# Two-layer trunk with state-space, retention, attention and gated feed-forward branches

A Trainium2 kernel in raw Bass, and a series of changes to it. Each change is traced through the code, then its result is given.

Each engine runs its own program over `DEPTH` = 2 layers while the activations `x` stay in SBUF. SP streams weight slabs into `RAW` = 2 slots of `raw`; `hi` on the Scalar engine copies a slab into `wh`, `lo` on Pool writes the remainder into `wl`, and PE multiplies from these `RING` = 4 slots. The semaphores `s_raw`, `s_hi`, `s_lo` and `s_mm` order that chain, and `s_ev` counts the PSUM tiles that the Scalar and Vector engines have evacuated. Two head slabs are prepared before the layer loop, slab 0's remainder on Pool and slab 1's on the Vector engine, counted by `s_lo0`. Each layer prepares the next layer's head slabs as slabs `N_SLABS` and `N_SLABS + 1`, and `layer_end` drains the engines between layers.

## The inputs

The reference program's inputs, by name, type and shape:

~~~text
x: float32 [1, 512, 1024]
norm1_g: float32 [2, 1024]
w_in: float32 [2, 1024, 6656]
ssm_lambda_re: float32 [2, 32, 64]
ssm_lambda_im: float32 [2, 32, 64]
ssm_log_dt: float32 [2, 32]
ssm_b_re: float32 [2, 32, 64, 16]
ssm_b_im: float32 [2, 32, 64, 16]
ssm_c_re: float32 [2, 32, 16, 64]
ssm_c_im: float32 [2, 32, 16, 64]
ssm_d: float32 [2, 512]
ssm_w_glu: float32 [2, 512, 512]
ret_gn_g: float32 [2, 512]
attn_qn_g: float32 [2, 64]
attn_kn_g: float32 [2, 64]
w_br_ssm: float32 [2, 512, 1024]
w_br_ret: float32 [2, 512, 1024]
w_br_att: float32 [2, 512, 1024]
w_o: float32 [2, 1024, 1024]
norm2_g: float32 [2, 1024]
ffn_w_up: float32 [2, 1024, 5632]
ffn_conv_w: float32 [2, 3, 5632]
ffn_conv_b: float32 [2, 5632]
ffn_w_down: float32 [2, 2816, 1024]
~~~

## The kernel

This version passes the check below. Parts that the changes do not touch are left out, as marked.

~~~python
from contextlib import ExitStack
import numpy as np
import concourse.bass as bass
from concourse import mybir
F32 = mybir.dt.float32
F32R = mybir.dt.float32r
ALU = mybir.AluOpType
ACT = mybir.ActivationFunctionType
AX_X = mybir.AxisListType.X
P = 128
EPS = 1e-6
MASKED = -1e30
DEPTH = 2
D = 1024
L = 512
DK = D // P
SSM_W = 512
SSM_H = 16
SSM_P = 64
ST = SSM_W // SSM_H * SSM_P // P
CH = 2 * SSM_H
RH = 4
RQ = 64
AH = 8
AD = 64
FH = 2816
FT = FH // P
TT = L // P
SLAB = 1024
RAW = 2
RING = 4
N_PROJ = 28
SEGS = (8, 8, FT - 16)
STREAM = []
def _stream(kind, n, kt, mt):
    first = len(STREAM)
    STREAM.extend([(kind, kt, mt)] * n)
    return first
S_PROJ = _stream("proj", N_PROJ, DK, 1)
S_GS = _stream("gate", DK, DK, 1)
S_GLU = _stream("glu", 4, 4, 1)
S_GR = _stream("gate", 4, DK, 1)
S_BS = _stream("branch", 4, 4, 2)
S_BR = _stream("branch", 2, 4, 2)
S_GR2 = _stream("gate", 4, DK, 1)
S_BR2 = _stream("branch", 2, 4, 2)
S_A = len(STREAM)
# ... lines 48 to 50 left out
S_O = _stream("residual", DK, DK, 1)
S_UP0 = _stream("up", 2 * SEGS[0], DK, 1)
S_UP1 = _stream("up", 2 * SEGS[1], DK, 1)
S_DN0 = _stream("residual", DK, SEGS[0], 1)
S_UP2 = _stream("up", 2 * SEGS[2], DK, 1)
S_DN1 = _stream("residual", DK, SEGS[1], 1)
S_DN2 = _stream("residual", DK, SEGS[2], 1)
N_SLABS = len(STREAM)
HEAD = 2
AHEAD = RING - 1
assert N_SLABS % RING == 0 and N_SLABS % RAW == 0
P3 = list(range(S_GS, S_A))
def width(n):
    n %= N_SLABS
    return STREAM[n][1] * STREAM[n][2] * P
def tile_of(n):
    return sum(mt for _, _, mt in STREAM[:n])
OWNER = ["act" if kind in ("proj", "gate", "glu") else "dve" for kind, _, mt in STREAM for _ in range(mt)]
def evacuated(t):
    return OWNER[t], OWNER[:t + 1].count(OWNER[t])
T_O = tile_of(S_O)
# ... lines 72 to 83 left out
PAR, N_PAR = _columns([("g2", DK), ("gn", RH), ("qn", 1), ("kn", 1), ("d", 4), ("cw", 3 * 2 * FT), ("cb", 2 * FT)])
EARLY, N_EARLY = _columns([("g1", DK), ("lre", ST), ("lim", ST), ("ldt", ST)])
U0, QR, KR, VR, GR, QA, KA, VA = 0, 4, 6, 8, 12, 16, 20, 24
CHUNK = 256
LEVELS = 9
BASE = 32
DIAG = [sum(L - P * i for i in range(j)) for j in range(TT + 1)]
TRI = [P * i * (i + 1) // 2 for i in range(TT + 1)]
N_POINTS = 2 * (N_PROJ - 2)
# ... lines 93 to 122 left out
RING_FILLS = [s for p in range(N_POINTS + 2 * len(P3)) for s in point_steps(p)]
FILL = {(step, i): n for n, (step, i, _) in enumerate(RING_FILLS)}
# ... lines 125 to 127 left out
def hybrid_trunk(nc, xT, wslab, par, early, bblk, cblk, cst, outT):
    ctx = ExitStack()
    with ctx:
        def sb(name, shape, dt=F32):
            return ctx.enter_context(nc.sbuf_tensor(name, shape, dt))
        sems = []
        def sem(name):
            s = ctx.enter_context(nc.semaphore(name))
# ... lines 136 to 160 left out
        KB = 1024
# ... lines 162 to 211 left out
        pg = ctx.enter_context(nc.psum_tensor("ps_gemm", [P, 2, L], F32))
        pb = ctx.enter_context(nc.psum_tensor("ps_pair", [P, 2, L], F32))
        py = ctx.enter_context(nc.psum_tensor("ps_out", [P, L], F32))
        pr2 = ctx.enter_context(nc.psum_tensor("ps_ring", [P, 2, L], F32))
        po = ctx.enter_context(nc.psum_tensor("ps_out2", [P, L], F32))
        s_x = [ctx.enter_context(nc.semaphore(f"x_loaded{i}")) for i in range(4)]
        s_small = ctx.enter_context(nc.semaphore("small_consts_loaded"))
        s_tables = ctx.enter_context(nc.semaphore("tables_loaded"))
        s_early0 = ctx.enter_context(nc.semaphore("first_early_params"))
        s_dt0, s_th0, s_sc0 = [ctx.enter_context(nc.semaphore(n)) for n in ("first_exp", "first_theta", "first_sincos")]
        s_blk0 = ctx.enter_context(nc.semaphore("first_blocks"))
        s_raw0 = [ctx.enter_context(nc.semaphore(f"first_raw{i}")) for i in range(HEAD)]
        s_hi0, s_lo0 = [ctx.enter_context(nc.semaphore(n)) for n in ("first_w_hi", "first_w_lo")]
        s_store = ctx.enter_context(nc.semaphore("stored"))
        s_go = ctx.enter_context(nc.semaphore("layer_go"))
        s_ack = ctx.enter_context(nc.semaphore("layer_ack"))
        s_q0, s_s0 = [ctx.enter_context(nc.semaphore(n)) for n in ("first_sq", "first_ssum")]
# ... lines 229 to 267 left out
        ENGINES = 5
        def layer_end(eng):
            eng.drain().then_inc(s_end, 1)
            eng.wait_ge(s_go, 1)
            eng.drain().then_inc(s_ack, 1)
# ... lines 273 to 283 left out
        def _(sp):
            sp.dma_start(er[:, :], early[0, :, :]).then_inc(s_early0, 16)
            for i in range(4):
                k = slice(i * DK // 4, (i + 1) * DK // 4)
                sp.dma_start(x[:, k, :], xT[:, k, :]).then_inc(s_x[i], 16)
            sp.dma_start(consts[:, 0:small], cst[:, 0:small]).then_inc(s_small, 16)
            for n in range(HEAD):
                sp.dma_start(raw[:, n, :], wslab[n, :, :]).then_inc(s_raw0[n], 16)
            sp.dma_start(cw_[:, :, :, :], cblk[0, :, :, :, :]).then_inc(s_blk0, 16)
            sp.dma_start(bw[:, :, :, :], bblk[0, :, :, :, :]).then_inc(s_blk0, 16)
            sp.dma_start(consts[:, small:], cst[:, small:]).then_inc(s_tables, 16)
            sp.wait_ge(s_lo0, HEAD)
            with sp.Fori(0, DEPTH) as l:
                sp.dma_start(pr[:, :], par[l, :, :]).then_inc(s_par, 16)
                for n in range(HEAD, N_SLABS + HEAD):
                    if n >= HEAD + RAW:
                        sp.wait_ge(s_lo, n - RAW + 1 - HEAD)
                    sp.dma_start(raw[:, n % RAW, 0:width(n)], wslab[l * N_SLABS + n, :, 0:width(n)])\
                      .then_inc(s_raw[n % RAW], 16)
                    if n == S_UP0 + 6:
                        sp.wait_ge(s_mm, tile_of(S_UP0) + 1)
                        sp.dma_start(er[:, :], early[l + 1, :, :]).then_inc(s_early, 16)
                        sp.dma_start(cw_[:, :, :, :], cblk[l + 1, :, :, :, :]).then_inc(s_blk, 16)
                        sp.dma_start(bw[:, :, :, :], bblk[l + 1, :, :, :, :]).then_inc(s_blk, 16)
                sp.wait_ge(s_blk, 32)
                layer_end(sp)
            sp.dma_start(outT, x[:, :, :]).then_inc(s_store, 16)
            sp.wait_ge(s_store, 16)
        @block.gpsimd
        def _(pool):
            G = nc.gpsimd
            def lo(n, sem_hi=s_hi, sem_lo=s_lo, before=HEAD):
                w = width(n)
                pool.wait_ge(sem_hi, n + 1 - before)
                G.tensor_tensor(wl[:, n % RING, 0:w], raw[:, n % RAW, 0:w], wh[:, n % RING, 0:w].bitcast(F32),
                                ALU.subtract).then_inc(sem_lo, 1)
            def s5_back_products(s):
                b = s % 2
                C, S = [ph[:, b, i:i + 1, :].to_broadcast([P, 2 * L // CHUNK, CHUNK]) for i in range(2)]
# ... lines 323 to 326 left out
                G.tensor_tensor(stt[:, :, :].rearrange("p a t -> p (a t)").rearrange("p (a t) -> p a t", t=CHUNK), src, C, ALU.mult)
                G.tensor_tensor(pq[:, :, :].rearrange("p a t -> p (a t)").rearrange("p (a t) -> p a t", t=CHUNK), src, S, ALU.mult)
                pool.drain().then_inc(s_bk, 1)
            def s5_back_sums(s):
                G.tensor_tensor(stt[:, 0, :], stt[:, 0, :], pq[:, 1, :], ALU.subtract)
                G.tensor_tensor(stt[:, 1, :], stt[:, 1, :], pq[:, 0, :], ALU.add)
                pool.drain().then_inc(s_st, 1)
            for k in range(DK):
                pool.wait_ge(s_q0, k + 1)
                if k == 0:
                    G.tensor_copy(ssum[:, :], sq[:, 0, :])
                else:
                    G.tensor_tensor(ssum[:, :], ssum[:, :], sq[:, k % 2, :], ALU.add)
                pool.drain().then_inc(s_s0, 1)
            lo(0, s_hi0, s_lo0, 0)
            with pool.Fori(0, DEPTH) as l:
                lo(2)
                lo(3)
                for p in range(N_POINTS):
                    if p % 2 == 0:
                        lo(4 + p // 2)
                    if p >= 3 and p % 3 == 0 and p <= 3 * ST:
                        s5_back_products(p // 3 - 1)
                    if p >= 3 and p % 3 == 1 and p <= 3 * ST + 1:
                        s5_back_sums(p // 3 - 1)
                for n in range(4 + N_POINTS // 2, N_SLABS + HEAD):
                    lo(n)
                pool.wait_ge(s_end, ENGINES - 1)
                pool.drain()
# ... lines 356 to 362 left out
        def _(pe):
            T = nc.tensor
            def bank_is_free(t):
                if tile_before(t) is not None:
                    who, count = evacuated(tile_before(t))
                    pe.wait_ge(s_ev[who], count)
            def slab(n, rh, rl, point=lambda i: None):
                _, kt, mts = STREAM[n]
                pe.wait_ge(s_lo, n + 1 - HEAD)
                vh = wh[:, n % RING, 0:width(n)].rearrange("p (k c) -> p k c", k=kt)
                vl = wl[:, n % RING, 0:width(n)].rearrange("p (k c) -> p k c", k=kt)
# ... lines 374 to 388 left out
            def slab_pair(n, rh, rl, ready):
                if n >= HEAD:
                    pe.wait_ge(s_lo, n + 2 - HEAD)
                for m in range(2):
                    bank_is_free(tile_of(n) + m)
# ... lines 394 to 406 left out
            X = (tiles(xh), tiles(xl))
# ... lines 408 to 418 left out
            def s5_in(s):
                t, j = s // 4, s % 4
                r = slice(CH * j, CH * (j + 1))
                pe.wait_ge(s_ev["act"], t + 1)
                if s >= 1:
                    pe.wait_ge(s_rot, s)
# ... lines 425 to 451 left out
            def ring_steps(p):
                for step, i, _ in point_steps(p):
                    if step == "swap_r":
                        if i == 0:
                            pe.wait_ge(s_ev["act"], KR + 2)
                        mm = T.matmul(claim(step, i), r_swap, proj[:, QR + i, :], start=True, stop=True)
                    if step == "turn_vr":
                        if i == 0:
                            pe.wait_ge(s_ev["act"], VR + 4)
                        mm = transposes(claim(step, i), VR, i, centred=True)
                    if step == "score_r":
# ... lines 463 to 509 left out
            def proj_point(p):
                if p % 3 == 0 and p < 3 * ST:
                    s5_in(p // 3)
                if p % 3 == 2 and 5 <= p < 3 * ST + 3:
                    s5_out(p // 3 - 1)
                ring_steps(p)
                ret_out(p)
            def att_point(p):
                if p < 8 and p % 2 == 1:
                    i = p // 2
                    pe.wait_ge(s_kw, i + 1)
                    if i == 0:
                        pe.wait_ge(s_rot, ST)
                    if i >= 2:
                        pe.wait_ge(s_ax, 2 * (i - 2) + 2)
                    for q in range(TT):
                        mm = T.transpose(pb[:, i % 2, P * q:P * (q + 1)], kwide[:, i % 2, P * q:P * (q + 1)], ident)
                    mm.then_inc(s_kb, 1)
                v = p - HEAD0
                if 0 <= v < TT * AH:
                    h, q = v // TT, v % TT
                    r = slice(AD * (h % 2), AD * (h % 2) + AD)
                    if v % (2 * TT) == 0:
                        pe.wait_ge(s_ax, h + 2)
                    if v == 0:
                        pe.wait_ge(s_ax, 8)
                    if v >= 2:
                        pe.wait_ge(s_ex, v - 1)
                    T.matmul(pb[:, v % 2, 0:P * (q + 1)], proj[r, QA + h // 2, P * q:P * (q + 1)],
                             proj[r, KA + h // 2, 0:P * (q + 1)], start=True, stop=True).then_inc(s_sc_, 1)
                ring_steps(N_POINTS + p)
                if v >= 7 and (v - 7) % 4 == 0 and (v - 7) // 4 < AH:
                    h = (v - 7) // 4
                    b = AD * (h % 2)
                    pe.wait_ge(s_read["act"], reads_until(FILL["turn_p", TT * h + 3])[1])
                    if h % 2 == 0 and h >= 2:
                        pe.wait_ge(s_yal, h // 2)
                    if h == 0:
                        pe.wait_ge(s_yp, 4)
                        pe.wait_ge(s_va2, 4)
                    for j in range(TT):
                        mm = T.matmul(py[b:b + AD, P * j:L], proj[:, VA + j, AD * h:AD * (h + 1)], pt[:, j, P * j:L],
                                      start=(j == 0), stop=(j == TT - 1), tile_position=(0, b))
                    mm.then_inc(s_pv, 1)
# ... lines 554 to 558 left out
            pe.wait_ge(s_s0, DK)
            pe.wait_ge(s_lo0, HEAD)
            with pe.Fori(0, DEPTH) as l:
                norm_stat(0)
# ... lines 563 to 593 left out
                slab_pair(S_UP0, *X, s_xl[1])
                for n in range(S_UP0 + 2, N_SLABS):
                    if STREAM[n][0] == "up":
                        slab(n, *X)
                    else:
                        seg = 0 if n < S_UP2 else 1 if n < S_DN2 else 2
                        if n in (S_DN0, S_DN1, S_DN2):
                            pe.wait_ge(s_hl, sum(SEGS[:seg + 1]))
                        slab(n, [hh[:, seg % 2, k, :] for k in range(8)], [hl[:, seg % 2, k, :] for k in range(8)])
                layer_end(pe)
        @block.scalar
        def _(act):
            A = nc.scalar
            def hi(n):
                w = width(n)
                if n >= HEAD:
                    act.wait_ge(s_raw[n % RAW], 16 * ((n - HEAD) // RAW + 1))
                else:
                    act.wait_ge(s_raw0[n], 16)
                if n >= RING:
                    act.wait_ge(s_mm, tile_of(n - RING + 1))
                A.activation(wh[:, n % RING, 0:w], raw[:, n % RAW, 0:w], ACT.Copy).then_inc(s_hi if n >= HEAD else s_hi0, 1)
            def square_step(k, i):
                if k >= 2:
                    act.wait_ge(s_su[i], k - 1)
                A.activation(sq[:, k % 2, :], x[:, k, :], ACT.Square).then_inc(s_sq[i], 1)
            def norm(i):
                A.activation(nst[:, 2, :], ident[:, 0:TT], ACT.Sqrt)
                act.wait_ge(s_rc[i], 1)
                A.activation(nst[:, 1, :], nst[:, 0, :], ACT.Sqrt).then_inc(s_rt[i], 1)
                for k in range(DK):
                    act.wait_ge(s_xn[i], k + 1)
                    A.activation(xh[:, k, :], xn[:, k % 4, :], ACT.Copy).then_inc(s_xh[i], 1)
                    if i == 0 and k in (2, 5):
                        hi(2 + k // 5)
            def evac(t, dst, func=ACT.Copy, scale=1.0):
                act.wait_ge(s_mm, t + 1)
                return A.activation(dst, bank_of(t), func, scale=scale).then_inc(s_ev["act"], 1)
            def copy_transposed(bank, first, x):
                for i in range(TT):
                    A.activation(proj[:, first + i, P * (i ^ x):P * ((i ^ x) + 1)], bank[:, P * i:P * (i + 1)], ACT.Copy)
            def read_done():
                act.drain().then_inc(s_read["act"], 1)
            def proj_point(p):
                v = p - RET0
                if 5 <= v < 9:
                    copy_transposed(filled(act, "turn_vr", v - 5), VR, v - 5)
                    act.drain().then_inc(s_vc, 1)
                    read_done()
                g = v - 8
                for h in range(RH):
                    if g == 4 * h + 5:
                        act.wait_ge(s_o, h + 1)
                        A.activation(rsq[:, :], po[:, :], ACT.Square).then_inc(s_q2, 1)
                        if h >= 2:
                            act.wait_ge(s_yrl, h - 1)
                        A.activation(osb[:, h % 2, :], po[:, :], ACT.Copy, scale=prm("gn")[:, h:h + 1]).then_inc(s_oc, 1)
                        act.drain()
                    if g == 4 * h + 7:
                        act.wait_ge(s_r2, h + 1)
                        A.activation(rst[:, h % 2, 1, :], rst[:, h % 2, 0, :], ACT.Sqrt).then_inc(s_rr, 1)
                    if g == 4 * h + 9:
                        act.wait_ge(s_yr, h + 1)
                        A.activation(yrh[:, h, :], osb[:, h % 2, :], ACT.Copy).then_inc(s_yrh, 1)
                m = p - MSQ0
                if m >= 0 and m % 2 == 0 and m < 16:
                    i = m // 2
                    if i >= 2:
                        act.wait_ge(s_fill, FILL["msq", i - 2] + 1)
                    act.wait_ge(s_ev["act"], QA + i + 1)
                    A.activation(asq[:, i % 2, :], proj[:, QA + i, :], ACT.Square).then_inc(s_as, 1)
                if m == 18:
                    act.wait_ge(s_ar, 1)
                    A.activation(ams[:, 1, :, :, :], ams[:, 0, :, :, :], ACT.Sqrt).then_inc(s_at, 1)
            def att_point(p):
                if p < 8 and p % 2 == 0:
                    i = p // 2
                    if i >= 2:
                        act.wait_ge(s_kb, i - 1)
                    A.activation(kwide[:, i % 2, :].rearrange("p (q d) -> p q d", d=AD),
                                 ams[:, 1, 4 + i, :, :].rearrange("p q h -> p (q h)").unsqueeze(2).to_broadcast([P, 2 * TT, AD]),
                                 ACT.Copy).then_inc(s_kw, 1)
                if 5 <= p < 9:
                    copy_transposed(filled(act, "turn_va", p - 5), VA, p - 5)
                    act.drain().then_inc(s_va2, 1)
                    read_done()
                v = p - HEAD0 - 1
                if 0 <= v < TT * AH:
                    h, q = v // TT, v % TT
                    act.wait_ge(s_mx, v + 1)
                    if v >= 4:
                        act.wait_ge(s_fill, FILL["turn_p", v - 4] + 1)
                    A.activation(pp[:, TRI[q]:TRI[q + 1]], pb[:, v % 2, 0:P * (q + 1)], ACT.Exp, bias=ast[:, 1, v % 2:v % 2 + 1],
                                 scale=ams[:, 0, h // 2, q, h % 2:h % 2 + 1], accum_out=ast[:, 2, v % 2:v % 2 + 1]).then_inc(s_ex, 1)
                w = p - HEAD0 - 3
                if 0 <= w < TT * AH:
                    h, q = w // TT, w % TT
                    bank = filled(act, "turn_p", w)
                    if h >= 1:
                        act.wait_ge(s_pv, h)
                    A.activation(pt[:, 0:q + 1, P * q:P * (q + 1)], bank[:, 0:P * (q + 1)].rearrange("p (j c) -> p j c", c=P),
                                 ACT.Copy)
                    read_done()
                v = p - HEAD0
                if v >= 12 and (v - 12) % 8 == 0 and (v - 12) // 8 < 4:
                    t = (v - 12) // 8
                    act.wait_ge(s_pv, 2 * t + 2)
                    A.activation(yah[:, t, :], py[:, :], ACT.Copy).then_inc(s_yah, 1)
# ... lines 702 to 712 left out
            for k in range(DK):
# ... lines 714 to 717 left out
                A.activation(sq[:, k % 2, :], x[:, k, :], ACT.Square).then_inc(s_q0, 1)
            hi(0)
            hi(1)
            act.wait_ge(s_small, 16)
            with act.Fori(0, DEPTH) as l:
                norm(0)
                act.wait_ge(s_par, 16)
                for n in range(N_PROJ):
                    if n >= 1:
                        hi(n + AHEAD)
                    for i in range(2):
                        if n >= 2:
                            proj_point(2 * (n - 2) + i)
                    evac(n, proj[:, n, :], ACT.Silu if GR <= n < GR + RH else ACT.Copy)
                act.drain()
                for t in range(4):
                    act.wait_ge(s_yp, t + 1)
                    A.activation(proj[:, U0 + t, :], proj[:, U0 + t, :], ACT.Gelu_apprx_tanh)
                act.drain()
                act.wait_ge(s_y, ST)
                act.wait_ge(s_yrl, RH)
                act.wait_ge(s_fill, FILL["msq", 7] + 1)
                for t in range(4):
                    A.activation(gh[:, t, :], proj[:, U0 + t, :], ACT.Copy).then_inc(s_gh, 1)
                for i, n in enumerate(P3):
                    kind = STREAM[n][0]
                    t = tile_of(n)
                    hi(n + AHEAD)
                    att_point(2 * i)
                    att_point(2 * i + 1)
                    if kind == "glu":
                        m = n - S_GLU
                        if m >= 2:
                            act.wait_ge(s_yl, m - 1)
                        evac(t, sg[:, m % 2, :], ACT.Tanh, 0.5)
                    if S_GLU < n <= S_GR:
                        m = n - S_GLU - 1
                        act.wait_ge(s_yf, m + 1)
                        A.activation(ysh[:, m, :], sg[:, m % 2, :], ACT.Copy, scale=0.5).then_inc(s_yh, 1)
                    if kind == "gate" and n < S_GLU:
                        evac(t, merged[:, n - S_GS, :], ACT.Tanh, 0.5)
                    elif kind == "gate":
                        q = n - S_GR if n < S_BS else n - S_GR2
                        if n == S_GR:
                            act.wait_ge(s_mm, tile_of(S_GR))
                        if n == S_GR2:
                            act.wait_ge(s_mg, 8 + 4)
                        evac(t, gates[:, q, :], ACT.Tanh, 0.5)
                for n in range(S_A, S_O):
                    hi(n + AHEAD)
                    if STREAM[n][0] == "gate":
                        j, q = (n - S_A) // 6, (n - S_A) % 6
                        if q == 0:
                            act.wait_ge(s_mg, 16 + 4 * j)
                        evac(tile_of(n), gates[:, q, :], ACT.Tanh, 0.5)
                act.wait_ge(s_mm, tile_of(S_O - 2))
                for k in range(DK):
                    act.wait_ge(s_mg, 16 + k + 1)
                    A.activation(xh[:, k, :], merged[:, k, :], ACT.Copy, scale=0.5).then_inc(s_mh, 1)
                dv = evacuated(tile_of(S_O))[1] - 1
                for k in range(DK):
                    hi(S_O + k + AHEAD)
                    if k >= 1:
                        act.wait_ge(s_ev["dve"], dv + k)
                        square_step(k - 1, 1)
                act.wait_ge(s_ev["dve"], dv + DK)
                square_step(DK - 1, 1)
                norm(1)
                g = 0
                for n in range(S_UP0, N_SLABS):
                    t = tile_of(n)
                    if n + AHEAD < N_SLABS + HEAD:
                        hi(n + AHEAD)
                    if STREAM[n][0] == "up":
                        m, b = (t - tile_of(S_UP0)) % 2, g % 2
                        act.wait_ge(s_mm, t + 1)
                        if g >= 2:
                            act.wait_ge(s_hd, g - 1)
                        f = m * FT + g
                        c0, w0 = PAR["cb"][0] + f, PAR["cw"][0] + 2 * 2 * FT + f
                        A.activation((cg, cu)[m][:, b, :], bank_of(t), ACT.Identity, bias=pr[:, c0:c0 + 1],
                                     scale=pr[:, w0:w0 + 1]).then_inc(s_c0, 1)
                        if m == 1:
# ... lines 801 to 804 left out
                            i = g - sum(SEGS[:seg])
                            if seg == 2 and i == 0:
                                act.wait_ge(s_mm, tile_of(S_UP2))
                            A.activation(hh[:, seg % 2, i, :], ht[:, b, :], ACT.Copy).then_inc(s_hh, 1)
                            g += 1
                    elif n == S_DN0:
                        act.wait_ge(s_early, 16)
                        s5_exp(s_dt, s_th, s_sc)
                    elif n == S_DN0 + 1:
                        s5_sin(s_th, s_sc)
                    if n > S_DN2:
                        act.wait_ge(s_ev["dve"], evacuated(t - 1)[1])
                        square_step(n - S_DN2 - 1, 0)
                act.wait_ge(s_ev["dve"], evacuated(tile_of(N_SLABS - 1))[1])
                square_step(DK - 1, 0)
                layer_end(act)
        @block.vector
        def _(dve):
            V = nc.vector
            def sum_step(k, sem_sq, sem_su):
                dve.wait_ge(sem_sq, k + 1)
                if k == 0:
                    V.tensor_copy(ssum[:, :], sq[:, 0, :])
                else:
                    V.tensor_tensor(ssum[:, :], ssum[:, :], sq[:, k % 2, :], ALU.add)
                dve.drain().then_inc(sem_su, 1)
            def norm(i, g):
                dve.wait_ge(s_ss[i], 1)
                V.tensor_scalar(nst[:, 0, :], po[:, 0:TT], 1.0 / D, EPS, ALU.mult, ALU.add)
                dve.drain()
                V.reciprocal(nst[:, 0, :], nst[:, 0, :]).then_inc(s_rc[i], 1)
                dve.wait_ge(s_rb[i], 1)
                for k in range(DK + 1):
# ... lines 838 to 844 left out
                    if k == 3 or k == 7:
                        dve.drain()
            def tt(out, a, b, op):
                V.tensor_tensor(out, a, b, op)
                return dve.drain()
            def s5_theta(sem_early, sem_dt, sem_th):
                dve.wait_ge(sem_early, 16)
                dve.wait_ge(sem_dt, 1)
                dt, lre, lim = sm[:, 0, :], prm("lre"), prm("lim")
                tt(sm[:, 1, :], lre, dt, ALU.mult).then_inc(sem_th, 1)
                tt(sm[:, 3, :], lim, dt, ALU.mult)
                two_pi = 2 * np.pi
# ... lines 857 to 865 left out
                for c in (c1, c2, c3):
                    V.scalar_tensor_tensor(sm[:, 3, :], sm[:, 7, :], -c, sm[:, 3, :], ALU.mult, ALU.add)
                    dve.drain()
                V.tensor_scalar(sm[:, 4, :], sm[:, 3, :], float(np.float32(3.1415925)), float(np.float32(-3.1415925)), ALU.min, ALU.max)
                dve.drain().then_inc(sem_th, 1)
            def s5_cos(sem_sc, sem_dt):
                dve.wait_ge(sem_sc, 1)
                dve.wait_ge(sem_dt, 2)
                sh, cos = sm[:, 6, :], sm[:, 8, :]
                tt(cos, sh, sh, ALU.mult)
                V.tensor_scalar(cos, cos, -2.0, 1.0, ALU.mult, ALU.add)
                dve.drain()
                V.tensor_copy(pw[:, 0, 0, :], cos)
                V.tensor_copy(pw[:, 1, 0, :], sm[:, 5, :])
                dve.drain()
            def s5_powers(levels):
                t1, t2 = sm[:, 14, :], sm[:, 15, :]
                for n in levels:
                    c, s = pw[:, 0, n - 1, :], pw[:, 1, n - 1, :]
                    V.tensor_tensor(t1, c, c, ALU.mult)
                    V.tensor_tensor(t2, s, s, ALU.mult)
                    V.scalar_tensor_tensor(pw[:, 1, n, :], c, 2.0, s, ALU.mult, ALU.mult)
                    dve.drain()
                    tt(pw[:, 0, n, :], t1, t2, ALU.subtract)
            def s5_first_phases(lv):
                if lv == 0:
                    V.memset(ph0[:, :, 0, 0:1], 1.0)
                    V.memset(ph0[:, :, 1, 0:1], 0.0)
                    dve.drain()
                n = 2 ** lv
                c = pw[:, 0, lv, :].unsqueeze(2).to_broadcast([P, ST, n])
                s = pw[:, 1, lv, :].unsqueeze(2).to_broadcast([P, ST, n])
                q1, q2, q3, q4 = [pq[:, i // 2, ST * BASE // 2 * (i % 2):ST * BASE // 2 * (i % 2) + ST * n]
                                  .rearrange("p (s c) -> p s c", s=ST) for i in range(4)]
                C, S = ph0[:, :, 0, 0:n], ph0[:, :, 1, 0:n]
                V.tensor_tensor(q1, C, c, ALU.mult)
                V.tensor_tensor(q2, S, s, ALU.mult)
                V.tensor_tensor(q3, C, s, ALU.mult)
                V.tensor_tensor(q4, S, c, ALU.mult)
                dve.drain()
                V.tensor_tensor(ph0[:, :, 0, n:2 * n], q1, q2, ALU.subtract)
                V.tensor_tensor(ph0[:, :, 1, n:2 * n], q3, q4, ALU.add)
                dve.drain()
            def s5_prepare_part(i):
                if i == 0:
                    s5_theta(s_early, s_dt, s_th)
                if i == 1:
                    s5_cos(s_sc, s_dt)
                if i in (2, 3, 4, 5):
                    s5_powers((2 * i - 3, 2 * i - 2))
                if 6 <= i < 11:
                    s5_first_phases(i - 6)
            def s5_output_blocks():
                lre, lim = prm("lre"), prm("lim")
                sin, r, cos = sm[:, 5, :], sm[:, 2, :], sm[:, 8, :]
                nre, nim, den, fr, fi, t1, t2 = [sm[:, 9 + i, :] for i in range(7)]
                tt(nre, cos, r, ALU.mult)
                V.tensor_scalar(nre, nre, -1.0, None, ALU.add)
                tt(nim, sin, r, ALU.mult)
                tt(t1, lre, lre, ALU.mult)
                tt(t2, lim, lim, ALU.mult)
                tt(den, t1, t2, ALU.add)
# ... lines 928 to 963 left out
            def s5_rotate(s):
                b = s % 2
                C, S = [ph[:, b, i:i + 1, :].to_broadcast([P, 2 * L // CHUNK, CHUNK]) for i in range(2)]
# ... lines 967 to 1001 left out
            def proj_point(p):
                v = p - RET0
                if 0 <= v < 4:
                    tl, sc = QR + v, (1.0, 1.0, RQ ** -0.5, RQ ** -0.5)[v]
                    V.scalar_tensor_tensor(rsq[:, :], filled(dve, "swap_r", v), sc, r_sin, ALU.mult, ALU.mult)
                    V.scalar_tensor_tensor(proj[:, tl, :], proj[:, tl, :], sc, r_cos, ALU.mult, ALU.mult)
                    read_done()
                    V.tensor_tensor(proj[:, tl, :], proj[:, tl, :], rsq[:, :], ALU.add).then_inc(s_ro, 1)
                    dve.drain()
                g = v - 8
                if 0 <= g < TT * RH:
                    h, j = g // TT, g % TT
                    bank = filled(dve, "score_r", g)
                    if h >= 1 and j == 0:
                        dve.wait_ge(s_o, h)
                    V.tensor_tensor(sd[:, DIAG[j]:DIAG[j + 1]], bank[:, P * j:L], decay[:, h, 0:L - P * j], ALU.mult)
                    read_done()
                    dve.drain().then_inc(s_rd, 1)
                for h in range(RH):
                    o, b = osb[:, h % 2, :], h % 2
                    if g == 4 * h + 6:
                        V.tensor_scalar(rst[:, b, 0, :], filled(dve, "var", h)[:, 0:TT], 1.0 / P, EPS, ALU.mult, ALU.add)
                        read_done()
                        V.reciprocal(rst[:, b, 0, :], rst[:, b, 0, :]).then_inc(s_r2, 1)
                    if g == 4 * h + 8:
                        dve.wait_ge(s_oc, h + 1)
                        dve.wait_ge(s_ev["act"], GR + h + 1)
                        V.tensor_tensor(o, o, filled(dve, "rstd_r", h), ALU.mult)
                        read_done()
                        V.tensor_tensor(o, o, proj[:, GR + h, :], ALU.mult).then_inc(s_yr, 1)
                    if g == 4 * h + 10:
                        dve.wait_ge(s_yrh, h + 1)
                        V.tensor_tensor(yrl[h], o, yrh[:, h, :].bitcast(F32), ALU.subtract).then_inc(s_yrl, 1)
                m = p - MSQ0 - 1
                if m >= 0 and m % 2 == 0 and m < 16:
                    V.tensor_scalar(ams[:, 0, m // 2, :, :].rearrange("p q h -> p (q h)"), filled(dve, "msq", m // 2)[:, 0:2 * TT],
                                    EPS, None, ALU.add)
                    read_done()
                if m == 15:
                    V.reciprocal(ams[:, 0, :, :, :], ams[:, 0, :, :, :]).then_inc(s_ar, 1)
                if m == 17:
                    dve.wait_ge(s_at, 1)
                    V.tensor_scalar(ams[:, 0, 0:4, :, :], ams[:, 1, 0:4, :, :], AD ** -0.5, None, ALU.mult)
                    dve.drain().then_inc(s_an, 1)
# ... lines 1046 to 1048 left out
            def att_point(p):
                if 1 <= p < 9:
                    i, half = (p - 1) // 2, (p - 1) % 2
                    a = proj[:, QA + i + 4 * half, :]
                    V.tensor_tensor(atmp[:, :], filled(dve, "swap_a", p - 1), a_sin, ALU.mult)
                    V.scalar_tensor_tensor(a, a, prm("kn" if half else "qn"), a_cos, ALU.mult, ALU.mult)
                    read_done()
                    V.tensor_tensor(a, a, atmp[:, :], ALU.add)
                    if half:
                        dve.drain()
                        dve.wait_ge(s_kb, i + 1)
                        V.tensor_tensor(a, a, pb[:, i % 2, :], ALU.mult)
                    dve.drain().then_inc(s_ax, 1)
                v = p - HEAD0
                if 0 <= v < TT * AH:
                    q, b = v % TT, v % 2
                    dve.wait_ge(s_sc_, v + 1)
                    diag = pb[:, b, P * q:P * (q + 1)]
                    V.tensor_tensor(diag, diag, mask, ALU.add)
                    dve.drain()
                    V.reduce_max(ast[:, 0, b:b + 1], pb[:, b, 0:P * (q + 1)], AX_X)
                    dve.drain()
                    h = v // TT
                    if v >= 2:
                        dve.wait_ge(s_ex, v - 1)
                    V.tensor_scalar(ast[:, 1, b:b + 1], ast[:, 0, b:b + 1], ams[:, 0, h // 2, q, h % 2:h % 2 + 1], -1.0,
                                    ALU.mult, ALU.mult).then_inc(s_mx, 1)
                w = v - 1
                if 0 <= w < TT * AH:
                    q, b = w % TT, w % 2
                    dve.wait_ge(s_ex, w + 1)
                    V.reciprocal(ast[:, 3, b:b + 1], ast[:, 2, b:b + 1])
                    dve.drain()
                    V.tensor_scalar(pp[:, TRI[q]:TRI[q + 1]], pp[:, TRI[q]:TRI[q + 1]], ast[:, 3, b:b + 1], None, ALU.mult)\
                     .then_inc(s_pn, 1)
                if v >= 13 and (v - 13) % 8 == 0 and (v - 13) // 8 < 4:
                    t = (v - 13) // 8
                    dve.wait_ge(s_yah, t + 1)
                    V.tensor_tensor(yal[:, t, :], py[:, :], yah[:, t, :].bitcast(F32), ALU.subtract).then_inc(s_yal, 1)
            def merge(t, k, gate=None):
                dve.wait_ge(s_mm, t + 1)
                o = merged[:, k, :]
                if gate is None:
                    V.scalar_tensor_tensor(o, o, 1.0, bank_of(t), ALU.add, ALU.mult)
                    dve.drain().then_inc(s_ev["dve"], 1)
                else:
                    m = mt[:, k % 2, :]
                    V.scalar_tensor_tensor(m, gate, 1.0, bank_of(t), ALU.add, ALU.mult)
                    dve.drain().then_inc(s_ev["dve"], 1)
                    V.tensor_tensor(o, o, m, ALU.add)
                dve.drain().then_inc(s_mg, 1)
            def residual(t, k):
                dve.wait_ge(s_mm, t + 1)
                V.tensor_tensor(x[:, k, :], x[:, k, :], bank_of(t), ALU.add)
                dve.drain().then_inc(s_ev["dve"], 1)
            s5_theta(s_early0, s_dt0, s_th0)
            s5_cos(s_sc0, s_dt0)
            s5_powers(range(1, LEVELS))
            for lv in range(5):
                s5_first_phases(lv)
            dve.wait_ge(s_hi0, 2)
            V.tensor_tensor(wl[:, 1, :], raw[:, 1, :], wh[:, 1, :].bitcast(F32), ALU.subtract).then_inc(s_lo0, 1)
            dve.wait_ge(s_small, 16)
            dve.wait_ge(s_blk0, 32)
            with dve.Fori(0, DEPTH) as l:
                norm(0, "g1")
                dve.drain()
                s5_phases(0)
                dve.wait_ge(s_par, 16)
                dve.wait_ge(s_tables, 16)
                for p in range(N_POINTS):
                    s = p // 3
                    if p % 3 == 0 and s < ST:
                        s5_rotate(s)
                    if p % 3 == 1 and s < ST:
                        s5_scan(s)
                    if p == 2:
                        s5_output_blocks()
                    if p % 3 == 2 and s + 1 < ST:
                        s5_phases(s + 1)
                    proj_point(p)
# ... lines 1130 to 1132 left out
                for i, n in enumerate(P3):
                    kind = STREAM[n][0]
                    t = tile_of(n)
                    if n == S_GS:
                        att_point(0)
                        for k in range(4):
                            dve.wait_ge(s_gh, k + 1)
                            V.tensor_tensor(gl[:, k, :], proj[:, U0 + k, :], gh[:, k, :].bitcast(F32), ALU.subtract).then_inc(s_gl, 1)
                    else:
                        att_point(2 * i)
                    if kind == "branch":
                        k = 2 * (n - (S_BS if n < S_BR else S_BR)) if n < S_GR2 else 4 + 2 * (n - S_BR2)
                        dve.wait_ge(s_ev["act"], OWNER[:t].count("act"))
                        merge(t, k, None if n < S_BR else gates[:, k % 4, :])
                    att_point(2 * i + 1)
                    if kind == "branch":
                        merge(t + 1, k + 1, None if n < S_BR else gates[:, k % 4 + 1, :])
                    if kind == "glu":
                        m = n - S_GLU
                        dve.wait_ge(s_ev["act"], evacuated(t)[1])
                        V.scalar_tensor_tensor(sg[:, m % 2, :], sg[:, m % 2, :], 1.0, proj[:, U0 + m, :], ALU.add, ALU.mult)\
                         .then_inc(s_yf, 1)
# ... lines 1155 to 1159 left out
                for n in range(S_A, S_O):
                    if STREAM[n][0] == "branch":
                        t = tile_of(n)
                        k = 4 * ((n - S_A) // 6) + 2 * ((n - S_A) % 6 - 4)
                        dve.wait_ge(s_ev["act"], OWNER[:t].count("act"))
                        for m in range(2):
                            merge(t + m, k + m, gates[:, k % 4 + m, :])
# ... lines 1167 to 1178 left out
                for n in range(S_UP0, N_SLABS):
                    t = tile_of(n)
                    if STREAM[n][0] == "up":
# ... lines 1182 to 1185 left out
                        for tap, sh in ((1, 1), (0, 2)):
# ... lines 1187 to 1189 left out
                            dr = dve.drain()
                        dr.then_inc(s_ev["dve"], 1)
                        dve.drain().then_inc(s_c1, 1)
                        if m == 1:
# ... lines 1194 to 1200 left out
                            V.tensor_tensor(hl[:, seg % 2, i, :], ht[:, b, :], hh[:, seg % 2, i, :].bitcast(F32),
                                            ALU.subtract).then_inc(s_hl, 1)
                            dve.drain()
                            g += 1
# ... lines 1205 to 1245 left out
def kernel(x, norm1_g, w_in, ssm_lambda_re, ssm_lambda_im, ssm_log_dt, ssm_b_re, ssm_b_im, ssm_c_re, ssm_c_im, ssm_d,
# ... lines 1247 to 1252 left out
    A = _np.asarray
# ... lines 1254 to 1278 left out
    def cols(a, n):
        return A(a).reshape(DEPTH, n, P).transpose(0, 2, 1)
# ... lines 1281 to 1303 left out
    args = [nc.dram_tensor(f"in_{n}", a.shape, _mybir.dt.from_np(a.dtype), kind="ExternalInput").ap() for n, a in arrays.items()]
    args.append(nc.dram_tensor("out_T", (P, DK, L), _mybir.dt.float32, kind="ExternalOutput").ap())
# ... lines 1306 to 1310 left out
~~~

## The check

Each version is built for the chip and then run in the instruction-level simulator with its race detector on. The run must end, and the outputs must be finite and agree with the reference within bounds. A version can fail by a data race (a PSUM bank conflict among them), a semaphore race, a deadlock, NaN or inf, wrong values, a read of memory that it has not written, or a refusal by the build. The simulator fills memory that was never written with NaN and refuses most reads of bytes that still belong to an earlier tile.

## Change 1, to the kernel above

This one passes the check and is taken as given; a later change starts from it.

~~~diff
--- before.py
+++ after.py
@@ -812,11 +812,10 @@
                         s5_exp(s_dt, s_th, s_sc)
                     elif n == S_DN0 + 1:
                         s5_sin(s_th, s_sc)
-                    if n > S_DN2:
-                        act.wait_ge(s_ev["dve"], evacuated(t - 1)[1])
-                        square_step(n - S_DN2 - 1, 0)
-                act.wait_ge(s_ev["dve"], evacuated(tile_of(N_SLABS - 1))[1])
-                square_step(DK - 1, 0)
+                dv = evacuated(tile_of(S_DN2))[1] - 1
+                for k in range(DK):
+                    act.wait_ge(s_ev["dve"], dv + k + 1)
+                    square_step(k, 0)
                 layer_end(act)
         @block.vector
         def _(dve):
~~~

## Change 2, on top of change 1

~~~diff
--- before.py
+++ after.py
@@ -57,7 +57,6 @@
 S_DN2 = _stream("residual", DK, SEGS[2], 1)
 N_SLABS = len(STREAM)
 HEAD = 2
-AHEAD = RING - 1
 assert N_SLABS % RING == 0 and N_SLABS % RAW == 0
 P3 = list(range(S_GS, S_A))
 def width(n):
@@ -338,7 +337,8 @@
                 else:
                     G.tensor_tensor(ssum[:, :], ssum[:, :], sq[:, k % 2, :], ALU.add)
                 pool.drain().then_inc(s_s0, 1)
-            lo(0, s_hi0, s_lo0, 0)
+            for n in range(HEAD):
+                lo(n, s_hi0, s_lo0, 0)
             with pool.Fori(0, DEPTH) as l:
                 lo(2)
                 lo(3)
@@ -607,7 +607,7 @@
             def hi(n):
                 w = width(n)
                 if n >= HEAD:
-                    act.wait_ge(s_raw[n % RAW], 16 * ((n - HEAD) // RAW + 1))
+                    act.wait_ge(s_raw[n % RAW], 16 * (n // RAW + 1 - HEAD // RAW))
                 else:
                     act.wait_ge(s_raw0[n], 16)
                 if n >= RING:
@@ -724,7 +724,7 @@
                 act.wait_ge(s_par, 16)
                 for n in range(N_PROJ):
                     if n >= 1:
-                        hi(n + AHEAD)
+                        hi(n + 3)
                     for i in range(2):
                         if n >= 2:
                             proj_point(2 * (n - 2) + i)
@@ -742,7 +742,7 @@
                 for i, n in enumerate(P3):
                     kind = STREAM[n][0]
                     t = tile_of(n)
-                    hi(n + AHEAD)
+                    hi(n + 3)
                     att_point(2 * i)
                     att_point(2 * i + 1)
                     if kind == "glu":
@@ -764,7 +764,7 @@
                             act.wait_ge(s_mg, 8 + 4)
                         evac(t, gates[:, q, :], ACT.Tanh, 0.5)
                 for n in range(S_A, S_O):
-                    hi(n + AHEAD)
+                    hi(n + 3)
                     if STREAM[n][0] == "gate":
                         j, q = (n - S_A) // 6, (n - S_A) % 6
                         if q == 0:
@@ -776,7 +776,7 @@
                     A.activation(xh[:, k, :], merged[:, k, :], ACT.Copy, scale=0.5).then_inc(s_mh, 1)
                 dv = evacuated(tile_of(S_O))[1] - 1
                 for k in range(DK):
-                    hi(S_O + k + AHEAD)
+                    hi(S_O + k + 3)
                     if k >= 1:
                         act.wait_ge(s_ev["dve"], dv + k)
                         square_step(k - 1, 1)
@@ -786,8 +786,8 @@
                 g = 0
                 for n in range(S_UP0, N_SLABS):
                     t = tile_of(n)
-                    if n + AHEAD < N_SLABS + HEAD:
-                        hi(n + AHEAD)
+                    if n + 3 < N_SLABS + HEAD:
+                        hi(n + 3)
                     if STREAM[n][0] == "up":
                         m, b = (t - tile_of(S_UP0)) % 2, g % 2
                         act.wait_ge(s_mm, t + 1)
@@ -894,17 +894,15 @@
                 n = 2 ** lv
                 c = pw[:, 0, lv, :].unsqueeze(2).to_broadcast([P, ST, n])
                 s = pw[:, 1, lv, :].unsqueeze(2).to_broadcast([P, ST, n])
-                q1, q2, q3, q4 = [pq[:, i // 2, ST * BASE // 2 * (i % 2):ST * BASE // 2 * (i % 2) + ST * n]
-                                  .rearrange("p (s c) -> p s c", s=ST) for i in range(4)]
+                q1 = pq[:, 0, 0:ST * n].rearrange("p (s c) -> p s c", s=ST)
+                q2 = pq[:, 1, 0:ST * n].rearrange("p (s c) -> p s c", s=ST)
                 C, S = ph0[:, :, 0, 0:n], ph0[:, :, 1, 0:n]
-                V.tensor_tensor(q1, C, c, ALU.mult)
-                V.tensor_tensor(q2, S, s, ALU.mult)
-                V.tensor_tensor(q3, C, s, ALU.mult)
-                V.tensor_tensor(q4, S, c, ALU.mult)
-                dve.drain()
-                V.tensor_tensor(ph0[:, :, 0, n:2 * n], q1, q2, ALU.subtract)
-                V.tensor_tensor(ph0[:, :, 1, n:2 * n], q3, q4, ALU.add)
-                dve.drain()
+                tt(q1, C, c, ALU.mult)
+                tt(q2, S, s, ALU.mult)
+                tt(ph0[:, :, 0, n:2 * n], q1, q2, ALU.subtract)
+                tt(q1, C, s, ALU.mult)
+                tt(q2, S, c, ALU.mult)
+                tt(ph0[:, :, 1, n:2 * n], q1, q2, ALU.add)
             def s5_prepare_part(i):
                 if i == 0:
                     s5_theta(s_early, s_dt, s_th)
@@ -1105,8 +1103,6 @@
             s5_powers(range(1, LEVELS))
             for lv in range(5):
                 s5_first_phases(lv)
-            dve.wait_ge(s_hi0, 2)
-            V.tensor_tensor(wl[:, 1, :], raw[:, 1, :], wh[:, 1, :].bitcast(F32), ALU.subtract).then_inc(s_lo0, 1)
             dve.wait_ge(s_small, 16)
             dve.wait_ge(s_blk0, 32)
             with dve.Fori(0, DEPTH) as l:
~~~

The change gives Pool both head slabs' `lo`, removes the Vector engine's subtraction for slab 1, writes `AHEAD` as 3, rewrites the `s_raw` count in `hi` without changing it (16 * (n // 2) either way), and computes `s5_first_phases` in two scratch regions, with a drain after each operation, instead of four. Two things are to be checked: whether `s_lo0` reaches `HEAD` only after `wl` slots 0 and 1 are written, and whether each reuse of `q1` and `q2` follows the completed read of their earlier contents.

Pool's prologue calls `lo(n, s_hi0, s_lo0, 0)` for n = 0 and 1. Each call waits for `s_hi0` at n + 1, which `hi(n)` raises when its copy into `wh` completes, and then writes `wl[:, n, :]` from `raw[:, n, :]` and `wh[:, n, :]`. Each subtraction carries one `then_inc(sem_lo, 1)`, and the Vector engine's increment is deleted together with its write. The total is 2 = `HEAD`, so the waits of SP and PE on `s_lo0` open only after both slots are written.

`tt` issues its operation and returns `dve.drain()`. The Trainium skill's page "PSUM — Partial Sum Buffer" states that a drain waits for the engine to go fully idle. The subtraction into `ph0[:, :, 0, n:2 * n]` has therefore finished reading before `tt(q1, C, s, ALU.mult)` overwrites `q1`, and the add runs after both second products. `C` and `S` are columns 0:n, outside what the level writes. With `ST` = 16 and n at most 16, a product fills at most 256 columns, bytes that `q1` and `q3` already held in the version it starts from.

Verdict: it passes the check.

Result: the version passed the check.

## Change 3, on top of change 2

~~~diff
--- before.py
+++ after.py
@@ -291,7 +291,6 @@
             sp.dma_start(cw_[:, :, :, :], cblk[0, :, :, :, :]).then_inc(s_blk0, 16)
             sp.dma_start(bw[:, :, :, :], bblk[0, :, :, :, :]).then_inc(s_blk0, 16)
             sp.dma_start(consts[:, small:], cst[:, small:]).then_inc(s_tables, 16)
-            sp.wait_ge(s_lo0, HEAD)
             with sp.Fori(0, DEPTH) as l:
                 sp.dma_start(pr[:, :], par[l, :, :]).then_inc(s_par, 16)
                 for n in range(HEAD, N_SLABS + HEAD):
@@ -881,11 +880,11 @@
                 t1, t2 = sm[:, 14, :], sm[:, 15, :]
                 for n in levels:
                     c, s = pw[:, 0, n - 1, :], pw[:, 1, n - 1, :]
-                    V.tensor_tensor(t1, c, c, ALU.mult)
-                    V.tensor_tensor(t2, s, s, ALU.mult)
+                    tt(t1, c, c, ALU.mult)
+                    tt(t2, s, s, ALU.mult)
+                    tt(pw[:, 0, n, :], t1, t2, ALU.subtract)
                     V.scalar_tensor_tensor(pw[:, 1, n, :], c, 2.0, s, ALU.mult, ALU.mult)
                     dve.drain()
-                    tt(pw[:, 0, n, :], t1, t2, ALU.subtract)
             def s5_first_phases(lv):
                 if lv == 0:
                     V.memset(ph0[:, :, 0, 0:1], 1.0)
~~~

The change removes the sync engine's wait on `s_lo0` before the layer loop and reorders `s5_powers` with a drain after each operation. Two things are to be checked: whether the loop's first loads into `raw` are ordered after `hi` and `lo` have read the head slabs there, and whether `t1` and `t2` are complete before the subtraction into `pw` reads them.

SP issues the head loads of slabs 0 and 1 into `raw` slots 0 and 1, then the block and table loads, and enters the loop with no wait. In the first layer n = 2 and 3 skip the `s_lo` wait, because `if n >= HEAD + RAW` is false below 4, and n % `RAW` gives slots 0 and 1 again. The deleted `sp.wait_ge(s_lo0, HEAD)` was what placed these loads behind `lo(0)` and `lo(1)`, and through them behind `hi` and the head loads.

The load of slab 2 thus writes slot 0 without having waited on `s_raw0[0]`. Both use SP's queue, but the Trainium skill's page "DMA: Bandwidth & Descriptors" says a later DMA's writes there may finish before an earlier one's; a wait on the first load's completion semaphore would order them, and none is left. The two writes race. The reads by `hi(0)` and `lo(0)` are unprotected too, but they follow the head load, so the pair of loads clashes first. On a chip slab 0's conversion can read slab 2's weights.

In `s5_powers`, `tt` drains after `t1` and after `t2`, so the subtraction reads complete values.

Verdict: it fails with a data race.

Result: the version failed with a data race.

~~~text
RaceCondition: Single-core race (core 0)
WRITE(w_raw) without proper synchronization with prior op WRITE(w_raw) that updates first_raw0 to 16, but this WRITE only waited on first_raw0 >= 0. Both are SDMA packets (numbered per (queue, engine) ring, over the whole run, in the order their producers registered them): prior is packets on HWDGE queue of SP (qSPDynamicHW) engines 0,1,2,3,4,5,6,7,8,9,10,11,12,13,14,15 (#6 on engine 0); current is packets on HWDGE queue of SP (qSPDynamicHW) engines 0,1,2,3,4,5,6,7,8,9,10,11,12,13,14,15 (#12 on engine 0): same ring (engine 0), but no packet from #6 up to (not including) #12 carries DMB or WB,  [cut]
[cut]
~~~

## Change 4, to the kernel above

~~~diff
--- before.py
+++ after.py
@@ -895,17 +895,15 @@
                 n = 2 ** lv
                 c = pw[:, 0, lv, :].unsqueeze(2).to_broadcast([P, ST, n])
                 s = pw[:, 1, lv, :].unsqueeze(2).to_broadcast([P, ST, n])
-                q1, q2, q3, q4 = [pq[:, i // 2, ST * BASE // 2 * (i % 2):ST * BASE // 2 * (i % 2) + ST * n]
-                                  .rearrange("p (s c) -> p s c", s=ST) for i in range(4)]
+                q1 = pq[:, 0, 0:ST * n].rearrange("p (s c) -> p s c", s=ST)
+                q2 = pq[:, 1, 0:ST * n].rearrange("p (s c) -> p s c", s=ST)
                 C, S = ph0[:, :, 0, 0:n], ph0[:, :, 1, 0:n]
-                V.tensor_tensor(q1, C, c, ALU.mult)
-                V.tensor_tensor(q2, S, s, ALU.mult)
-                V.tensor_tensor(q3, C, s, ALU.mult)
-                V.tensor_tensor(q4, S, c, ALU.mult)
-                dve.drain()
-                V.tensor_tensor(ph0[:, :, 0, n:2 * n], q1, q2, ALU.subtract)
-                V.tensor_tensor(ph0[:, :, 1, n:2 * n], q3, q4, ALU.add)
-                dve.drain()
+                tt(q1, C, c, ALU.mult)
+                tt(q2, S, s, ALU.mult)
+                tt(ph0[:, :, 0, n:2 * n], q1, q2, ALU.subtract)
+                tt(q1, C, s, ALU.mult)
+                tt(q2, S, c, ALU.mult)
+                tt(ph0[:, :, 1, n:2 * n], q1, q2, ALU.add)
             def s5_prepare_part(i):
                 if i == 0:
                     s5_theta(s_early, s_dt, s_th)
~~~

The change computes `s5_first_phases` with two scratch regions of `pq` instead of four, each product and sum going through `tt`. Two things are to be checked: whether `q1` and `q2` are rewritten only after the subtraction that reads them has finished, and whether the columns of `ph0` written by that subtraction are disjoint from the `C` and `S` that the later products read.

`tt` issues one `V.tensor_tensor` and returns `dve.drain()`, and by the Trainium skill's page "PSUM — Partial Sum Buffer" a drain waits until the engine is fully idle. The order in a level is `q1` = C·c, `q2` = S·s, the subtraction, `q1` = C·s, `q2` = S·c, the add, with a drain after each. The subtraction has finished before `q1` is rewritten, and the add starts with both new products complete. `q1` and `q2` lie in different halves of `pq`; `ST` = 16 and n up to 16 give at most 256 columns, the bytes that the earlier `q1` and `q3` occupied.

Over lv = 0 to 4, n = 2 ** lv runs from 1 to 16. The subtraction writes `ph0[:, :, 0, n:2 * n]`, while `C` and `S` are columns 0:n of planes 0 and 1, so the second pair of products reads unchanged values. The add writes plane 1 in columns n:2n, a slice that ends at 32 = `BASE` on the last level. The factors `c` and `s` come from `pw`, which the function does not write. The next level reads columns 0:2n after the final drain.

Verdict: it passes the check.

Result: the version passed the check.
